# A change to a kernel

A Trainium2 kernel in Tile for eight cores. Each change is traced through the code before it is run; then its result is given, and at the end why.

## The inputs

From the reference program:

~~~python
D_MODEL = 1024
BATCH = 1
SEQ = 1024
DEPTH = 1
CHUNK = 64
D_MIX = D_MODEL
D_A = D_MIX // 2
H_A = 4
C_A = D_A // H_A
MIX_BLOCK = 128
D_B = D_MIX - D_A
HEAD_DIM = 64
H_B = D_B // HEAD_DIM
KV_B = 2
GQA = H_B // KV_B
WINDOW = 128
WIN_CHUNKS = WINDOW // CHUNK
N_BUCKETS = 32
MAX_DISTANCE = 128
IN_WIDTH = 2 * D_A + D_B + 2 * KV_B * HEAD_DIM
D_FF = -(-8 * D_MODEL // (3 * 256)) * 256
EPS = 1e-6
NEG = -1e30
kernel_name = "hybrid_sgu_swa_sink_t5_trunk"
_drawn_inputs = setup_float32
def setup_float32(seed: int = 0) -> dict:
    key = jax.random.key(0)
    ks = jax.random.split(key, 18)
    f32 = jnp.float32
    nrm = lambda k, shape, s: jax.random.normal(k, shape, f32) * s
    return {
        "x": nrm(ks[0], (BATCH, SEQ, D_MODEL), 1.0),
        "mix_norm_g": 1.0 + nrm(ks[1], (DEPTH, D_MODEL), 0.05),
        "w_in": nrm(ks[2], (DEPTH, D_MODEL, IN_WIDTH), D_MODEL ** -0.5),
        "sgu_ln_g": 1.0 + nrm(ks[3], (DEPTH, D_A), 0.05),
        "sgu_ln_b": nrm(ks[4], (DEPTH, D_A), 0.02),
        "sgu_w": nrm(ks[5], (DEPTH, H_A, MIX_BLOCK, MIX_BLOCK), MIX_BLOCK ** -0.5),
        "sgu_b": 1.0 + nrm(ks[6], (DEPTH, H_A, MIX_BLOCK), 0.1),
        "sinks": nrm(ks[7], (DEPTH, H_B), 0.5),
        "rel_bias": nrm(ks[8], (N_BUCKETS, H_B), 0.5),
        "group_norm_g": 1.0 + nrm(ks[9], (DEPTH, D_MIX), 0.05),
        "w_out": nrm(ks[10], (DEPTH, D_MIX, D_MODEL), D_MIX ** -0.5),
        "ffn_norm_g": 1.0 + nrm(ks[11], (DEPTH, D_MODEL), 0.05),
        "w_gate": nrm(ks[12], (DEPTH, D_MODEL, D_FF), D_MODEL ** -0.5),
        "w_up": nrm(ks[13], (DEPTH, D_MODEL, D_FF), D_MODEL ** -0.5),
        "w_down": nrm(ks[14], (DEPTH, D_FF, D_MODEL), D_FF ** -0.5),
        "final_norm_g": 1.0 + nrm(ks[15], (D_MODEL,), 0.05),
    }
def setup_float32(seed=0):
    import zlib
    import numpy as np
    out = dict(_drawn_inputs(seed))
    spreads = {}
    factors = {'sgu_ln_g': 11.454, 'sgu_ln_b': 27.865, 'sinks': 46.696, 'sgu_b': 3.105}
    for name, (base, spread) in spreads.items():
        noise = np.random.default_rng([zlib.crc32(name.encode()), seed]).standard_normal(out[name].shape)
        drawn = base * np.exp(spread * noise) if base else spread * noise
        out[name] = __import__('jax').numpy.asarray(drawn.astype(out[name].dtype))
    for name, factor in factors.items():
        out[name] = (out[name] * factor).astype(out[name].dtype)
    return out
def setup_inputs():
    return {k: jnp.asarray(v).astype(jnp.bfloat16) for k, v in setup_float32(0).items()}
~~~

## The kernel

This version passes the check below.

~~~python
import math
import ml_dtypes
import numpy as np
from concourse import bass, mybir
from concourse.libnrt import PhysicalAddress, get_dma_mask_from_physical, logical_to_physical_core_id
BF = mybir.dt.bfloat16
F32 = mybir.dt.float32
POOL = mybir.EngineType.Pool
ACTF = mybir.ActivationFunctionType
ALU = mybir.AluOpType
AX = mybir.AxisListType
EPS = 1e-6
NF = 11
def input_shard_spec():
    return {
        "w_gate": (None, None, "hbm"),
        "w_up": (None, None, "hbm"),
    }
def core_of(arm, rank):
    log = arm.logical - arm.logical % 8 + rank
    pa = PhysicalAddress.from_phys(logical_to_physical_core_id(log, arm.node_id_4), arm.node_id_4)
    return pa, get_dma_mask_from_physical(arm.pa.phys, pa.phys)
def bucket(rel):
    n = abs(rel)
    if n < 8:
        v = n
    else:
        v = 8 + int(np.float32(np.log(np.float32(n) / np.float32(8))) / np.float32(math.log(16)) * np.float32(8))
        v = min(v, 15)
    return v + (16 if rel > 0 else 0)
def tables():
    bf = ml_dtypes.bfloat16
    tab = np.zeros((128, 448), np.float32)
    tab[:, 0:128] = np.eye(128)
    for q in range(128):
        tab[63 - q % 64, 128 + q] = 1.0
    tab[64, 128:192] = 1.0
    for s in range(191):
        tab[bucket(s - 127), 256 + s] = 8.0
    mask = np.zeros((8, 8, 128), np.float32)
    mask[0, :, :64] = -1e30
    blocks = np.zeros((4, 512), np.float32)
    for h in range(4):
        blocks[h, h * 128:(h + 1) * 128] = 1.0
    return {k: np.ascontiguousarray(v.astype(bf)) for k, v in
            dict(const=tab, mask=mask.reshape(8, 1024), blocks=blocks).items()}
def kernel(tc, ins, outs):
    nc = tc.nc
    out = outs[0]
    groups = [list(range(8))]
    tab = {k: nc.inline_tensor(v, name="tab_" + k) for k, v in tables().items()}
    pid = nc.partition_id()
    h = nc.snap(pid % 2)
    prev = (pid + 7) % 8
    with (
        tc.sbuf_pool(name="sb", bufs=1) as sb,
        tc.psum_pool(name="acc", bufs=6) as pacc,
        tc.psum_pool(name="ptr", bufs=2) as ptr,
        tc.tile_pool(name="dr", bufs=1, space=bass.MemoryType.DRAM) as dr,
    ):
        def S(name, shape, dt=BF, tag=None):
            return sb.tile(shape, dt, name=name, tag=tag or name)
        def acc(name, shape=(128, 512), dt=F32):
            return pacc.tile(list(shape), dt, name=name, tag="acc")
        def trp(name, shape):
            return ptr.tile(list(shape), BF, name=name, tag="tr")
        wz = S("wz", [128, 512])
        nc.vector.memset(wz[:], 0.0)
        eps_t = S("eps_t", [128, 1], F32)
        nc.vector.memset(eps_t[:], EPS)
        x = ins["x"][0]
        win = ins["w_in"][0].rearrange("(k p) c -> p k c", p=128)
        const = S("const", [128, 448])
        nc.scalar.dma_start(out=const[:], in_=tab["const"][:, :])
        ident = const[:, 0:128]
        flip = const[0:65, 128:256]
        onehot = const[0:32, 256:448]
        rb = S("rb", [32, 8])
        nc.scalar.dma_start(out=rb[:], in_=ins["rel_bias"][:, :])
        vec = S("vec", [24, 128])
        nc.scalar.dma_start(out=vec[0:8, :], in_=ins["mix_norm_g"][0].rearrange("(a b) -> a b", b=128))
        nc.scalar.dma_start(out=vec[8:16, :], in_=ins["group_norm_g"][0].rearrange("(a b) -> a b", b=128))
        nc.scalar.dma_start(out=vec[16:24, :], in_=ins["ffn_norm_g"][0].rearrange("(a b) -> a b", b=128))
        lnr = S("lnr", [1, 2, 512])
        nc.gpsimd.dma_start(out=lnr[:, 0, :], in_=ins["sgu_ln_g"][0:1, :])
        nc.gpsimd.dma_start(out=lnr[:, 1, :], in_=ins["sgu_ln_b"][0:1, :])
        sbt = S("sbt", [4, 128])
        nc.gpsimd.dma_start(out=sbt[:], in_=ins["sgu_b"][0])
        blocks = S("blocks", [4, 512])
        nc.gpsimd.dma_start(out=blocks[:], in_=tab["blocks"][:, :])
        warm = S("warm", [128, 1], F32)
        nc.scalar.activation(warm[:], eps_t[:], ACTF.Sqrt)
        xo = S("xo", [128, 1024])
        nc.sync.dma_start(out=xo[:], in_=x[bass.ds(pid * 128, 128), :])
        xh = S("xh", [64, 1024])
        nc.sync.dma_start(out=xh[:], in_=x[bass.ds(prev * 128 + 64, 64), :])
        wkv = S("wkv", [128, 8, 256])
        nc.sync.dma_start(out=wkv[:, 0:4, :], in_=win[:, 0:4, 1536:1792])
        nc.sync.dma_start(out=wkv[:, 4:8, :], in_=win[:, 4:8, 1536:1792])
        wq = S("wq", [128, 8, 512])
        nc.sync.dma_start(out=wq[:, :, 0:256], in_=win[:, :, 1024:1280])
        nc.sync.dma_start(out=wq[:, :, 256:512], in_=win[:, :, 1280:1536])
        biasu = S("biasu", [65, 8, 128])
        tsb = S("tsb", [8, 192])
        td = dr.tile([8, 192], BF, name="td")
        wva = S("wva", [128, 8, 512])
        wone = S("wone", [1, 128])
        nc.vector.memset(wone[:], 1.0)
        def spin(n, name):
            t = acc(name)
            for _ in range(n):
                nc.tensor.matmul(t[:], wz[:, 0:128], wz[:], start=True, stop=True)
        spin(3, "spin0")
        tps = acc("tps", [8, 192])
        nc.tensor.matmul(tps[:], rb[:], onehot, start=True, stop=True)
        nc.vector.tensor_copy(tsb[:], tps[:])
        nc.gpsimd.dma_start(out=td[:], in_=tsb[:])
        tda = td[:]
        nc.sync.dma_start(out=biasu[0:64, :, :], in_=bass.AP(tda.tensor, tda.offset, [[1, 64], [192, 8], [1, 128]]))
        nc.sync.dma_start(out=biasu[64:65, :, :].rearrange("p a b -> p (a b)"), in_=tab["mask"][bass.ds(pid, 1), :])
        sink = S("sink", [128, 8])
        nc.sync.dma_start(out=sink[:], in_=ins["sinks"][0:1, :].to_broadcast([128, 8]))
        nc.sync.dma_start(out=wva[:, 0:4, :], in_=win[:, 0:4, 512:1024])
        nc.sync.dma_start(out=wva[:, 4:8, :], in_=win[:, 4:8, 512:1024])
        sw = S("sw", [128, 4, 128])
        nc.sync.dma_start(out=sw[:], in_=ins["sgu_w"][0].rearrange("h p q -> p h q"))
        wu = S("wu", [128, 8, 512])
        nc.sync.dma_start(out=wu[:, 0:4, :], in_=win[:, 0:4, 0:512])
        nc.sync.dma_start(out=wu[:, 4:8, :], in_=win[:, 4:8, 0:512])
        wo = S("wo", [128, 8, 1024])
        wov = ins["w_out"][0].rearrange("(k p) c -> p k c", p=128)
        nc.sync.dma_start(out=wo[:, 4:8, :], in_=wov[:, 4:8, :])
        nc.sync.dma_start(out=wo[:, 0:4, 0:512], in_=wov[:, 0:4, 0:512])
        nc.sync.dma_start(out=wo[:, 0:4, 512:1024], in_=wov[:, 0:4, 512:1024])
        wgv = ins["w_gate"][0].rearrange("(k p) c -> p k c", p=128)
        wupv = ins["w_up"][0].rearrange("(k p) c -> p k c", p=128)
        chunks = [(0, 2), (2, 4), (4, 6), (6, 8), (8, 11)]
        wg, wup = [], []
        for i, (a, b) in enumerate(chunks):
            if i < 4:
                tg = S(f"wg{i}", [128, 8, (b - a) * 128])
                tu = S(f"wup{i}", [128, 8, (b - a) * 128])
            else:
                tg = S(f"wg{i}", [128, 8, 512], tag="wq")[:, :, 0:(b - a) * 128]
                tu = S(f"wup{i}", [128, 8, 512], tag="wva")[:, :, 0:(b - a) * 128]
            wg.append(tg)
            wup.append(tu)
        def load_chunk(i):
            a, b = chunks[i]
            nc.sync.dma_start(out=wg[i][:] if i < 4 else wg[i], in_=wgv[:, :, a * 128:b * 128])
            nc.sync.dma_start(out=wup[i][:] if i < 4 else wup[i], in_=wupv[:, :, a * 128:b * 128])
        load_chunk(0)
        load_chunk(1)
        wdn = [S(f"wdn{i}", [128, NF, 512]) for i in range(2)]
        gfin = S("gfin", [128, 512])
        gfin2 = S("gfin2", [128, 256])
        def load_rest():
            for i in range(2, len(chunks)):
                load_chunk(i)
            for i in range(2):
                row = h * 1408 if i == 0 else (1 - h) * 1408
                src = ins["w_down"][0][bass.ds(row, 1408), :].rearrange("(j p) (e b c) -> p j e b c", p=128, e=2, b=2)
                for ja, jb in ((0, 6), (6, 11)):
                    for e in range(2):
                        nc.sync.dma_start(out=wdn[i][:, ja:jb, e * 256:(e + 1) * 256],
                                          in_=src[:, ja:jb, e, bass.ds(h, 1), :].squeeze(2))
            fg = ins["final_norm_g"][:].rearrange("(e b c) -> b e c", e=2, b=2)[bass.ds(h, 1)]
            for e in range(2):
                nc.sync.dma_start(out=gfin[:, e * 256:(e + 1) * 256], in_=fg[:, e].to_broadcast([128, 256]))
                nc.sync.dma_start(out=gfin2[e * 64:(e + 1) * 64, :], in_=fg[:, e].to_broadcast([64, 256]))
        gat0 = S("gat0", [128, 4, 2, 512])
        gat1 = S("gat1", [128, 4, 2, 256])
        gat2 = S("gat2", [128, 4, 2, 256])
        gst0, gst1, gst2 = [S(f"gst{i}", [128, 4, 2], F32) for i in range(3)]
        h2T = S("h2T", [128, 2, 8, 128])
        res = S("res", [128, 2, 512])
        rbc = S("rbc", [128, 2, 128], F32)
        ones = S("ones", [128, 128], F32)
        nc.gpsimd.memset(ones[:], 1.0)
        gT = S("gT", [128, NF, 256])
        gP = S("gP", [128, NF, 256])
        nc.gpsimd.memset(gat0[:].rearrange("p a b c -> p (a b c)").bitcast(F32), 1.0)
        for t in (gat1, gat2):
            nc.gpsimd.memset(t[:].rearrange("p a b c -> p (a b c)").bitcast(F32), 1.0)
        for t in (gst0, gst1, gst2):
            nc.vector.memset(t[:], 1.0)
        fold = S("fold", [128, 128], F32)
        for c in range(2):
            nc.vector.tensor_tensor(fold[:, c * 64:(c + 1) * 64], ident[:, 0:64], ident[:, 64:128], ALU.add)
        mhalf = S("mhalf", [128, 4], F32)
        nc.vector.memset(mhalf[:], -0.5)
        scr = S("scr", [128, 1024])
        def rsqrt(name, src, width=1, scale=None, parts=128):
            t = S(name + "_e", [parts, width], F32)
            nc.vector.tensor_scalar(t[:], src, scale, EPS, ALU.mult, ALU.add)
            r = S(name + "_r", [parts, width], F32)
            nc.gpsimd.tensor_tensor(r[:], t[:], mhalf[0:parts, 0:width], ALU.pow)
            return r
        def x_norm(name, src, parts):
            ss = S(name + "_ss", [parts, 1], F32)
            nc.scalar.activation(scr[0:parts, :], src, ACTF.Square, accum_out=ss[:])
            rt = S(name + "_rt", [parts, 1], F32)
            nc.scalar.activation(rt[:], ss[:], ACTF.Sqrt, bias=eps_t[0:parts, :], scale=1.0 / 1024)
            r = S(name + "_r", [parts, 1], F32)
            nc.vector.reciprocal(r[:], rt[:])
            xn = S(name + "_n", [parts, 1024])
            nc.vector.tensor_scalar(xn[:], src, r[:], None, ALU.mult)
            return xn
        with (
            tc.collective(
                replica_groups=groups,
                shared_outs=[gat0[:], gat1[:], gat2[:], gst0[:], gst1[:], gst2[:], h2T[:], rbc[:], res[:], gP[:]],
                sems=11,
            ) as cc,
            tc.manual_schedule(engines={mybir.EngineType.PE, mybir.EngineType.Activation, mybir.EngineType.DVE}),
        ):
            sem_h, sem_r, sem_g0, sem_g1, sem_g2, sem_o0, sem_o1, sem_o2, sem_s0, sem_s1, sem_s2 = cc.sems
            vps = trp("vps", [128, 24])
            nc.tensor.transpose(vps[:], vec[:], ident[0:24, 0:24])
            cols = S("cols", [128, 24], F32)
            def gcols(a, n, w):
                return cols[:, a:a + n].unsqueeze(2).to_broadcast([128, n, w])
            nc.vector.tensor_copy(cols[:], vps[:])
            lnps = [acc(f"lnps{i}") for i in range(2)]
            lngb = S("lngb", [128, 2, 512])
            for i in range(2):
                nc.tensor.matmul(lnps[i][:], wone[:], lnr[:, i, :], start=True, stop=True)
            spin(4, "spin1")
            xon = x_norm("xo", xo[:], 128)
            xhn = x_norm("xh", xh[:], 64)
            nc.scalar.activation(warm[:], eps_t[:], ACTF.Exp)
            for i in range(2):
                nc.scalar.copy(lngb[:, i, :], lnps[i][:])
            hT = S("hT", [128, 8, 192])
            for n in range(2):
                tp = trp(f"xoT{n}", [128, 4, 128])
                for k in range(4):
                    nc.tensor.transpose(tp[:, k, :], xon[:, (n * 4 + k) * 128:(n * 4 + k + 1) * 128], ident)
                nc.vector.tensor_tensor(hT[:, n * 4:n * 4 + 4, 64:192], tp[:], gcols(n * 4, 4, 128), ALU.mult)
            tph = trp("xhT", [128, 8, 64])
            for k in range(8):
                nc.tensor.transpose(tph[:, k, :], xhn[:, k * 128:(k + 1) * 128], ident[0:64, 0:64])
            nc.vector.tensor_tensor(hT[:, :, 0:64], tph[:], gcols(0, 8, 64), ALU.mult)
            vw = S("vw", [128, 2, 2, 65])
            nc.gpsimd.memset(vw[:], 1.0)
            def v_proj(c):
                vp = acc(f"vp{c}", [128, 128])
                for k in range(8):
                    nc.tensor.matmul(vp[:], hT[:, k, c * 64:c * 64 + 128], wkv[:, k, 128:256],
                                     start=(k == 0), stop=(k == 7))
                nc.scalar.copy(vw[:, c, :, 0:64], vp[:].rearrange("p (g d) -> p g d", g=2))
            v_proj(1)
            kps = acc("kps", [128, 192])
            for k in range(8):
                nc.tensor.matmul(kps[:], wkv[:, k, 0:128], hT[:, k, :], start=(k == 0), stop=(k == 7))
            kT = S("kT", [128, 2, 192])
            nc.vector.tensor_copy(kT[:, 0, :], kps[:])
            qT = S("qT", [128, 4, 128])
            def q_proj(n):
                qps = acc(f"qps{n}", [128, 2, 128])
                for t in range(2):
                    for k in range(8):
                        c0 = (n * 2 + t) * 128
                        nc.tensor.matmul(qps[:, t, :], wq[:, k, c0:c0 + 128], hT[:, k, 64:192],
                                         start=(k == 0), stop=(k == 7))
                nc.vector.tensor_copy(qT[:, n * 2:n * 2 + 2, :], qps[:])
            q_proj(0)
            ksw = acc("ksw", [128, 192])
            for c in range(2):
                nc.tensor.matmul(ksw[c * 64:(c + 1) * 64, :], ident[:, (1 - c) * 64:(2 - c) * 64], kT[:, 0, :],
                                 start=True, stop=True, skip_group_check=True)
            nc.vector.tensor_copy(kT[:, 1, :], ksw[:])
            L = [acc(f"L{r}", [128, 4, 128]) for r in range(2)]
            bview = biasu[:].rearrange("p (t r) c -> p r t c", r=2)
            sview = sink[:].rearrange("p (t r) -> p r t", r=2)
            for r in range(2):
                nc.tensor.matmul(L[r][:], flip, bview[:, r], start=True, stop=False, skip_group_check=True)
            q_proj(1)
            for r in range(2):
                ps = slice(r * 64, (r + 1) * 64)
                for t in range(4):
                    for c in range(2):
                        nc.tensor.matmul(
                            L[r][c * 64:(c + 1) * 64, t, :], qT[ps, t, c * 64:(c + 1) * 64],
                            kT[ps, (t // 2) ^ r, c * 64:c * 64 + 128],
                            start=False, stop=(t == 3), skip_group_check=True)
            v_proj(0)
            mx = S("mx", [128, 2, 4], F32)
            m = S("m", [128, 2, 4], F32)
            nm = S("nm", [128, 2, 4], F32)
            sm = S("sm", [128, 2, 4], F32)
            p = S("p", [128, 8, 128])
            es = S("es", [128, 2, 4], F32)
            for r in range(2):
                nc.vector.reduce_max(mx[:, r, :], L[r][:], axis=AX.X)
                nc.vector.scalar_tensor_tensor(m[:, r, :], mx[:, r, :], 0.125, sview[:, r, :], ALU.mult, ALU.max)
                nc.vector.tensor_scalar(nm[:, r, :], m[:, r, :], -1.0, None, ALU.mult)
                for t in range(4):
                    hd = r * 4 + t
                    nc.scalar.activation(p[:, hd, :], L[r][:, t, :], ACTF.Exp,
                                         bias=nm[:, r, t:t + 1], scale=0.125)
            nc.vector.tensor_tensor(sm[:], sview, m[:], ALU.subtract)
            nc.scalar.activation(es[:], sm[:], ACTF.Exp)
            vaps = acc("vaps")
            for k in range(8):
                nc.tensor.matmul(vaps[:], hT[:, k, 64:192], wva[:, k, :], start=(k == 0), stop=(k == 7))
            vg = S("vg", [128, 512], F32)
            nc.scalar.activation(vg[:], vaps[:], ACTF.Gelu_apprx_tanh)
            pT = S("pT", [128, 8, 128])
            for r in range(2):
                ptp = trp(f"ptp{r}", [128, 4, 128])
                for t in range(4):
                    nc.tensor.transpose(ptp[:, t, :], p[:, r * 4 + t, :], ident)
                nc.vector.tensor_copy(pT[:, r * 4:(r + 1) * 4, :], ptp[:])
            ups = acc("ups")
            swT = S("swT", [128, 4, 128])
            swp = trp("swp", [128, 4, 128])
            for k in range(4):
                nc.tensor.transpose(swp[:, k, :], sw[:, k, :], ident)
            nc.vector.tensor_copy(swT[:], swp[:])
            nc.vector.memset(swT[64:128, :, 0:64], 0.0)
            def u_proj(ka, kb):
                for k in range(ka, kb):
                    nc.tensor.matmul(ups[:], hT[:, k, 64:192], wu[:, k, :], start=(k == 0), stop=(k == 7))
            u_proj(0, 4)
            den = S("den", [128, 8], F32)
            rden = S("rden", [128, 8], F32)
            yb = S("yb", [128, 512])
            yps = [acc(f"yps{g}", [128, 4, 65]) for g in range(2)]
            for hd in range(8):
                for c in range(2):
                    nc.tensor.matmul(yps[hd // 4][c * 64:(c + 1) * 64, hd % 4, :],
                                     pT[:, (hd % 2) * 4 + hd // 2, c * 64:(c + 1) * 64],
                                     vw[:, c, hd // 4, :], start=True, stop=True, skip_group_check=True)
            u_proj(4, 8)
            def y_evac(g):
                hs = slice(g * 4, g * 4 + 4)
                nc.vector.tensor_tensor(den[:, hs].rearrange("p (t r) -> p t r", r=2),
                                        yps[g][:, :, 64].rearrange("p (t r) -> p t r", r=2),
                                        es[:].rearrange("p r t -> p t r")[:, g * 2:g * 2 + 2], ALU.add)
                nc.vector.reciprocal(rden[:, hs], den[:, hs])
                nc.vector.tensor_tensor(yb[:, g * 256:(g + 1) * 256].rearrange("p (h c) -> p h c", c=64),
                                        yps[g][:, :, 0:64], rden[:, hs].unsqueeze(2).to_broadcast([128, 4, 64]), ALU.mult)
            y_evac(0)
            st = S("st", [128, 6], F32)
            nc.vector.bn_stats(st[:], vg[:])
            mv = S("mv", [128, 2], F32)
            nc.vector.bn_aggr(mv[:], st[:])
            rln = rsqrt("ln", mv[:, 1:2], scale=1.0)
            y_evac(1)
            yT = S("yT", [128, 8, 128])
            def transpose_group(base, name, src):
                t = trp(name, [128, 4, 128])
                for k in range(4):
                    nc.tensor.transpose(t[:, k, :], src[:, k * 128:(k + 1) * 128], ident)
                nc.vector.tensor_tensor(yT[:, base:base + 4, :], t[:], gcols(8 + base, 4, 128), ALU.mult)
            def group_rstd(name, src):
                ss = S(name + "_ss", [128, 1], F32)
                nc.scalar.activation(scr[:, 0:512], src, ACTF.Square, accum_out=ss[:])
                return rsqrt(name, ss[:], scale=1.0 / 512)
            vn = S("vn", [128, 512], F32)
            nc.vector.scalar_tensor_tensor(vn[:], vg[:], mv[:, 0:1], lngb[:, 0, :], ALU.subtract, ALU.mult)
            vn3 = S("vn3", [128, 512])
            nc.vector.scalar_tensor_tensor(vn3[:], vn[:], rln[:], lngb[:, 1, :], ALU.mult, ALU.add)
            transpose_group(4, "ybT", yb)
            spin(4, "spin2")
            ug = S("ug", [128, 512], F32)
            nc.scalar.activation(ug[:], ups[:], ACTF.Gelu_apprx_tanh)
            rb_ = group_rstd("gb", yb[:])
            tmid = S("tmid", [128, 1024], F32)
            opb = [acc(f"opb{n}") for n in range(2)]
            def out_b(n):
                sl = slice(n * 512, (n + 1) * 512)
                for k in range(4, 8):
                    nc.tensor.matmul(opb[n][:], yT[:, k, :], wo[:, k, sl], start=(k == 4), stop=(k == 7))
                nc.vector.scalar_tensor_tensor(tmid[:, sl], opb[n][:], rb_[:], xo[:, sl], ALU.mult, ALU.add)
            mixp = acc("mixp")
            nc.tensor.matmul(mixp[:], sbt[:], blocks[:], start=True, stop=False, skip_group_check=True)
            for k in range(4):
                nc.tensor.matmul(mixp[:, k * 128:(k + 1) * 128], swT[:, k, :], vn3[:, k * 128:(k + 1) * 128],
                                 start=False, stop=(k == 3), skip_group_check=True)
            ya = S("ya", [128, 512])
            nc.vector.tensor_tensor(ya[:], mixp[:], ug[:], ALU.mult)
            ra_ = group_rstd("ga", ya[:])
            yat = trp("yaT", [128, 4, 128])
            for k in range(4):
                nc.tensor.transpose(yat[:, k, :], ya[:, k * 128:(k + 1) * 128], ident)
            nc.vector.tensor_tensor(yT[:, 0:4, :], yat[:], gcols(8, 4, 128), ALU.mult)
            out_b(0)
            out_b(1)
            x1b = S("x1b", [128, 1024])
            ss2 = S("ss2", [128, 2], F32)
            opa = [acc(f"opa{n}") for n in range(2)]
            tx = []
            for n in range(2):
                sl = slice(n * 512, (n + 1) * 512)
                for k in range(4):
                    nc.tensor.matmul(opa[n][:], yT[:, k, :], wo[:, k, sl], start=(k == 0), stop=(k == 3))
            for n in range(2):
                sl = slice(n * 512, (n + 1) * 512)
                nc.vector.scalar_tensor_tensor(x1b[:, sl], opa[n][:], ra_[:], tmid[:, sl], ALU.mult, ALU.add)
                nc.scalar.activation(scr[:, sl], x1b[:, sl], ACTF.Square, accum_out=ss2[:, n:n + 1])
                t = trp(f"h2T{n}", [128, 4, 128])
                for k in range(4):
                    c0 = (n * 4 + k) * 128
                    nc.tensor.transpose(t[:, k, :], x1b[:, c0:c0 + 128], ident)
                tx.append(t)
            for n in range(2):
                nc.vector.tensor_tensor(h2T[:, 0, n * 4:(n + 1) * 4, :], tx[n][:], gcols(16 + n * 4, 4, 128), ALU.mult)
            def to_partner(msgs, sem):
                for arm in tc.SwitchCoreId([POOL], n=128):
                    s = arm.logical % 2
                    pa, mask = core_of(arm, (arm.logical % 8) ^ 1)
                    for dst, src, buf in msgs(s):
                        cc.remote_dma(dst, src, remote_sem=sem, pid=pa.pnc, routing_id=pa.rid, dma_engine_mask=mask)
                    cc.wait_inc(sem, len(msgs(s)) * mask.bit_count(), acquire=[m[2] for m in msgs(s)])
            to_partner(lambda s: [(h2T[:, 1], h2T[:, 0], h2T[:, 1])], sem_h)
            s2 = S("s2", [128, 1], F32)
            nc.vector.tensor_tensor(s2[:], ss2[:, 0:1], ss2[:, 1:2], ALU.add)
            r2 = rsqrt("f", s2[:], scale=1.0 / 1024)
            diag = S("diag", [128, 128], F32)
            nc.vector.tensor_scalar(diag[:], ident, r2[:], None, ALU.mult)
            def own_scale():
                rps = acc("rps", [128, 128])
                nc.tensor.matmul(rps[:], ones[:], diag[:], start=True, stop=True)
                nc.vector.tensor_copy(rbc[:, 0, :], rps[:])
                x1v = x1b[:].rearrange("p (e b c) -> p b e c", e=2, b=2)
                resv = res[:].rearrange("p s (e c) -> p s e c", e=2)
                nc.vector.tensor_copy(resv[:, bass.ds(h, 1)].squeeze(1), x1v[:, bass.ds(h, 1)].squeeze(1))
                resp = S("resp", [128, 512])
                nc.vector.tensor_copy(resp[:].rearrange("p (e c) -> p e c", e=2), x1v[:, bass.ds(1 - h, 1)].squeeze(1))
                to_partner(lambda s: [(rbc[:, 1], rbc[:, 0], rbc[:, 1]),
                                      (res[:, s], resp[:], res[:, 1 - s])], sem_r)
                for t in wg[2:] + wup[2:] + wdn:
                    nc.vector.memset(t[0:1, 0, 0:1], 0.0)
                load_rest()
            sends = {3: (0, 4, sem_g0), 7: (4, 8, sem_g1), 10: (8, 11, sem_g2)}
            where = {f: (i, (f - a) * 128) for i, (a, b) in enumerate(chunks) for f in range(a, b)}
            gss = [S(f"gs{i}", [128, 256], F32) for i in range(3)]
            uss = [S(f"us{i}", [128, 256]) for i in range(3)]
            sgs = [S(f"sg{i}", [128, 256]) for i in range(3)]
            gus = {}
            def gate_up(f, part):
                i, c0 = where[f]
                if f not in gus:
                    gus[f] = acc(f"gu{f}", [128, 2, 2, 128])
                for j, w in enumerate((wg[i], wup[i])):
                    for k in range(8):
                        if part is None:
                            o, rhs = gus[f][:, j], h2T[:, :, k, :]
                        else:
                            o, rhs = gus[f][:, j, part, :], h2T[:, part, k, :]
                        nc.tensor.matmul(o, w[:, k, c0:c0 + 128], rhs, start=(k == 0), stop=(k == 7),
                                         skip_group_check=True)
            def activate(f):
                gu, gs, us, sg = gus[f], gss[f % 3], uss[f % 3], sgs[f % 3]
                rb2 = rbc[:].rearrange("p a b -> p (a b)")
                nc.vector.tensor_tensor(gs[:], gu[:, 0].rearrange("p a b -> p (a b)"), rb2, ALU.mult)
                nc.scalar.activation(sg[:], gs[:], ACTF.Silu)
                nc.vector.tensor_tensor(us[:], gu[:, 1].rearrange("p a b -> p (a b)"), rb2, ALU.mult)
                nc.vector.tensor_tensor(gT[:, f, bass.ds(h * 128, 128)], sg[:, 0:128], us[:, 0:128], ALU.mult)
                nc.vector.tensor_tensor(gT[:, f, bass.ds((1 - h) * 128, 128)], sg[:, 128:256], us[:, 128:256], ALU.mult)
            gate_up(0, 0)
            gate_up(1, 0)
            own_scale()
            gate_up(0, 1)
            activate(0)
            gate_up(1, 1)
            activate(1)
            for f in range(2, NF):
                gate_up(f, None)
                activate(f)
                if f in sends:
                    fa, fb, sem = sends[f]
                    for arm in tc.SwitchCoreId([POOL], n=128):
                        pa, mask = core_of(arm, (arm.logical % 8) ^ 1)
                        cc.remote_dma(gP[:, fa:fb, :], gT[:, fa:fb, :], remote_sem=sem, pid=pa.pnc,
                                      routing_id=pa.rid, dma_engine_mask=mask)
                        cc.wait_inc(sem, mask.bit_count(), acquire=[gP[:, fa:fb, :]])
            nc.scalar.activation(warm[:], eps_t[:], ACTF.Sqrt)
            def to_root(msgs):
                for arm in tc.SwitchCoreId([POOL], n=128):
                    r = arm.logical % 8
                    if r:
                        pa, mask = core_of(arm, 0)
                        for dst, src, sem in msgs:
                            cc.remote_dma(dst(r // 2, r % 2), src, remote_sem=sem,
                                          pid=pa.pnc, routing_id=pa.rid, dma_engine_mask=mask)
            def gathered(waits):
                for arm in tc.SwitchCoreId([POOL], n=128):
                    if arm.logical % 8 == 0:
                        n = 0
                        for q in range(1, 8):
                            src = core_of(arm, q)[0]
                            n += get_dma_mask_from_physical(src.phys, arm.pa.phys).bit_count()
                        for sem, msgs, buf in waits:
                            cc.wait_inc(sem, n * msgs, acquire=[buf])
            def final_rstd(name, tot):
                rt = S(name + "_rt", [128, 4], F32)
                nc.scalar.activation(rt[:], tot, ACTF.Sqrt, bias=eps_t[:], scale=1.0 / 1024)
                rf = S(name + "_rf", [128, 4], F32)
                nc.vector.reciprocal(rf[:], rt[:])
                return rf
            ss3 = S("ss3", [128, 2], F32)
            for e in range(2):
                cs = slice(e * 256, (e + 1) * 256)
                dps = acc(f"dps0{e}", [128, 256])
                nc.tensor.matmul(dps[:], ident, res[:, 0, cs], start=True, stop=False)
                for i, g in enumerate((gT, gP)):
                    for j in range(NF):
                        nc.tensor.matmul(dps[:], g[:, j, 0:128], wdn[i][:, j, cs],
                                         start=False, stop=(i == 1 and j == NF - 1))
                nc.scalar.activation(scr[:, 0:256], dps[:], ACTF.Square, accum_out=ss3[:, e:e + 1])
                nc.vector.tensor_tensor(gat0[:, 0, 0, cs], dps[:], gfin[:, cs], ALU.mult)
                if e == 0:
                    to_root([(lambda a, b: gat0[:, a, b, 0:256], gat0[:, 0, 0, 0:256], sem_o0)])
            nc.vector.tensor_tensor(gst0[:, 0, 0:1], ss3[:, 0:1], ss3[:, 1:2], ALU.add)
            to_root([(lambda a, b: gst0[:, a, b:b + 1], gst0[:, 0, 0:1], sem_s0),
                     (lambda a, b: gat0[:, a, b, 256:512], gat0[:, 0, 0, 256:512], sem_o0)])
            gathered([(sem_s0, 1, gst0[:]), (sem_o0, 2, gat0[:])])
            def finish0():
                outt = S("outt", [128, 4, 1024], tag="wo0")
                tot = S("tot0", [128, 4], F32)
                nc.vector.tensor_tensor(tot[:], gst0[:, :, 0], gst0[:, :, 1], ALU.add)
                rf = final_rstd("f0", tot[:])
                for a in range(4):
                    src = gat0[:, a].rearrange("p b (e c) -> p b e c", e=2)
                    dst = outt[:, a, :].rearrange("p (e b c) -> p b e c", e=2, b=2)
                    if a == 1:
                        nc.scalar.activation(dst, src, ACTF.Copy, scale=rf[:, a:a + 1])
                    else:
                        nc.vector.tensor_scalar(dst, src, rf[:, a:a + 1], None, ALU.mult)
                with tc.If(pid == 0):
                    for a in (0, 2, 1, 3):
                        nc.sync.dma_start(out=out[0, a * 256:a * 256 + 128, :], in_=outt[:, a, :])
            def finish1(q):
                outq = S(f"outq{q}", [128, 4, 2, 256], tag=f"outq{q}")
                fps = acc(f"fps{q}", [128, 8])
                gs = (gst1, gst2)[q]
                nc.tensor.matmul(fps[:], fold[:], gs[:].rearrange("p a b -> p (a b)"), start=True, stop=True)
                tot = S(f"tot1{q}", [128, 4], F32)
                nc.vector.reduce_sum(tot[:], fps[:].rearrange("p (a b) -> p a b", b=2), axis=AX.X)
                rf = final_rstd(f"f1{q}", tot[:])
                ga = (gat1, gat2)[q]
                for a in (3, 0, 1, 2):
                    if a == 3:
                        nc.scalar.activation(outq[:, a], ga[:, a], ACTF.Copy, scale=rf[:, a:a + 1])
                    else:
                        nc.vector.tensor_scalar(outq[:, a], ga[:, a], rf[:, a:a + 1], None, ALU.mult)
                rows = out[0].rearrange("(a s q r) (e f) -> s q e r a f", s=2, q=2, r=64, e=2)
                with tc.If(pid == 0):
                    for e in range(2):
                        nc.sync.dma_start(out=rows[1, q, e],
                                          in_=outq[e * 64:(e + 1) * 64].rearrange("p a b c -> p a (b c)"))
            for q in range(2):
                dps = acc(f"dps1{q}", [128, 256])
                for e in range(2):
                    nc.tensor.matmul(dps[e * 64:(e + 1) * 64, :], ident[:, q * 64:(q + 1) * 64],
                                     res[:, 1, e * 256:(e + 1) * 256], start=True, stop=False, skip_group_check=True)
                for i, g in enumerate((gT, gP)):
                    for j in range(NF):
                        for e in range(2):
                            nc.tensor.matmul(dps[e * 64:(e + 1) * 64, :], g[:, j, 128 + q * 64:192 + q * 64],
                                             wdn[i][:, j, e * 256:(e + 1) * 256],
                                             start=False, stop=(i == 1 and j == NF - 1), skip_group_check=True)
                sem, ssem = ((sem_o1, sem_s1), (sem_o2, sem_s2))[q]
                gs, ga = ((gst1, gat1), (gst2, gat2))[q]
                nc.scalar.activation(scr[:, 0:256], dps[:], ACTF.Square, accum_out=gs[:, 0, 0:1])
                nc.vector.tensor_tensor(ga[:, 0, 0, :], dps[:], gfin2[:], ALU.mult)
                to_root([(lambda a, b: gs[:, a, b:b + 1], gs[:, 0, 0:1], ssem),
                         (lambda a, b: ga[:, a, b, :], ga[:, 0, 0, :], sem)])
                gathered([(ssem, 1, gs[:]), (sem, 1, ga[:])])
                if q == 0:
                    finish0()
                else:
                    finish1(0)
                    finish1(1)
~~~

## The check

Each version is built for the chip and then run in the instruction-level simulator with its race detector on. The run must end, and the outputs must be finite and agree with the reference within bounds. A version can fail by a data race, a semaphore race, a deadlock, NaN or inf, wrong values, a read of memory that it has not written, or a refusal by the build. The simulator fills memory that was never written with NaN and refuses most reads of bytes that still belong to an earlier tile. Tile gives a tile its slot at its first write; tiles of one tag take their slots in the order in which the code first writes them, while other ready work may be reordered; a deadlock over slots is found when the kernel is built.

## Change 1, to the kernel above

~~~diff
--- before.py
+++ after.py
@@ -77,13 +77,12 @@
         onehot = const[0:32, 256:448]
         rb = S("rb", [32, 8])
         nc.scalar.dma_start(out=rb[:], in_=ins["rel_bias"][:, :])
-        vec = S("vec", [24, 128])
-        nc.scalar.dma_start(out=vec[0:8, :], in_=ins["mix_norm_g"][0].rearrange("(a b) -> a b", b=128))
-        nc.scalar.dma_start(out=vec[8:16, :], in_=ins["group_norm_g"][0].rearrange("(a b) -> a b", b=128))
-        nc.scalar.dma_start(out=vec[16:24, :], in_=ins["ffn_norm_g"][0].rearrange("(a b) -> a b", b=128))
         lnr = S("lnr", [1, 2, 512])
         nc.gpsimd.dma_start(out=lnr[:, 0, :], in_=ins["sgu_ln_g"][0:1, :])
         nc.gpsimd.dma_start(out=lnr[:, 1, :], in_=ins["sgu_ln_b"][0:1, :])
+        vec2 = S("vec2", [16, 128])
+        nc.gpsimd.dma_start(out=vec2[0:8, :], in_=ins["group_norm_g"][0].rearrange("(a b) -> a b", b=128))
+        nc.gpsimd.dma_start(out=vec2[8:16, :], in_=ins["ffn_norm_g"][0].rearrange("(a b) -> a b", b=128))
         sbt = S("sbt", [4, 128])
         nc.gpsimd.dma_start(out=sbt[:], in_=ins["sgu_b"][0])
         blocks = S("blocks", [4, 512])
@@ -94,12 +93,11 @@
         nc.sync.dma_start(out=xo[:], in_=x[bass.ds(pid * 128, 128), :])
         xh = S("xh", [64, 1024])
         nc.sync.dma_start(out=xh[:], in_=x[bass.ds(prev * 128 + 64, 64), :])
+        vec = S("vec", [8, 128])
+        nc.sync.dma_start(out=vec[:], in_=ins["mix_norm_g"][0].rearrange("(a b) -> a b", b=128))
         wkv = S("wkv", [128, 8, 256])
         nc.sync.dma_start(out=wkv[:, 0:4, :], in_=win[:, 0:4, 1536:1792])
         nc.sync.dma_start(out=wkv[:, 4:8, :], in_=win[:, 4:8, 1536:1792])
-        wq = S("wq", [128, 8, 512])
-        nc.sync.dma_start(out=wq[:, :, 0:256], in_=win[:, :, 1024:1280])
-        nc.sync.dma_start(out=wq[:, :, 256:512], in_=win[:, :, 1280:1536])
         biasu = S("biasu", [65, 8, 128])
         tsb = S("tsb", [8, 192])
         td = dr.tile([8, 192], BF, name="td")
@@ -114,7 +112,10 @@
         tps = acc("tps", [8, 192])
         nc.tensor.matmul(tps[:], rb[:], onehot, start=True, stop=True)
         nc.vector.tensor_copy(tsb[:], tps[:])
-        nc.gpsimd.dma_start(out=td[:], in_=tsb[:])
+        nc.sync.dma_start(out=td[:], in_=tsb[:])
+        wq = S("wq", [128, 8, 512])
+        nc.sync.dma_start(out=wq[:, :, 0:256], in_=win[:, :, 1024:1280])
+        nc.sync.dma_start(out=wq[:, :, 256:512], in_=win[:, :, 1280:1536])
         tda = td[:]
         nc.sync.dma_start(out=biasu[0:64, :, :], in_=bass.AP(tda.tensor, tda.offset, [[1, 64], [192, 8], [1, 128]]))
         nc.sync.dma_start(out=biasu[64:65, :, :].rearrange("p a b -> p (a b)"), in_=tab["mask"][bass.ds(pid, 1), :])
@@ -215,17 +216,17 @@
             tc.manual_schedule(engines={mybir.EngineType.PE, mybir.EngineType.Activation, mybir.EngineType.DVE}),
         ):
             sem_h, sem_r, sem_g0, sem_g1, sem_g2, sem_o0, sem_o1, sem_o2, sem_s0, sem_s1, sem_s2 = cc.sems
-            vps = trp("vps", [128, 24])
-            nc.tensor.transpose(vps[:], vec[:], ident[0:24, 0:24])
+            vps = trp("vps", [128, 8])
+            nc.tensor.transpose(vps[:], vec[:], ident[0:8, 0:8])
             cols = S("cols", [128, 24], F32)
             def gcols(a, n, w):
                 return cols[:, a:a + n].unsqueeze(2).to_broadcast([128, n, w])
-            nc.vector.tensor_copy(cols[:], vps[:])
+            nc.vector.tensor_copy(cols[:, 0:8], vps[:])
             lnps = [acc(f"lnps{i}") for i in range(2)]
             lngb = S("lngb", [128, 2, 512])
             for i in range(2):
                 nc.tensor.matmul(lnps[i][:], wone[:], lnr[:, i, :], start=True, stop=True)
-            spin(4, "spin1")
+            spin(2, "spin1")
             xon = x_norm("xo", xo[:], 128)
             xhn = x_norm("xh", xh[:], 64)
             nc.scalar.activation(warm[:], eps_t[:], ACTF.Exp)
@@ -313,6 +314,9 @@
                     nc.tensor.transpose(ptp[:, t, :], p[:, r * 4 + t, :], ident)
                 nc.vector.tensor_copy(pT[:, r * 4:(r + 1) * 4, :], ptp[:])
             ups = acc("ups")
+            vps2 = trp("vps2", [128, 16])
+            nc.tensor.transpose(vps2[:], vec2[:], ident[0:16, 0:16])
+            nc.vector.tensor_copy(cols[:, 8:24], vps2[:])
             swT = S("swT", [128, 4, 128])
             swp = trp("swp", [128, 4, 128])
             for k in range(4):
@@ -341,19 +345,14 @@
                 nc.vector.reciprocal(rden[:, hs], den[:, hs])
                 nc.vector.tensor_tensor(yb[:, g * 256:(g + 1) * 256].rearrange("p (h c) -> p h c", c=64),
                                         yps[g][:, :, 0:64], rden[:, hs].unsqueeze(2).to_broadcast([128, 4, 64]), ALU.mult)
-            y_evac(0)
             st = S("st", [128, 6], F32)
             nc.vector.bn_stats(st[:], vg[:])
             mv = S("mv", [128, 2], F32)
             nc.vector.bn_aggr(mv[:], st[:])
             rln = rsqrt("ln", mv[:, 1:2], scale=1.0)
+            y_evac(0)
             y_evac(1)
             yT = S("yT", [128, 8, 128])
-            def transpose_group(base, name, src):
-                t = trp(name, [128, 4, 128])
-                for k in range(4):
-                    nc.tensor.transpose(t[:, k, :], src[:, k * 128:(k + 1) * 128], ident)
-                nc.vector.tensor_tensor(yT[:, base:base + 4, :], t[:], gcols(8 + base, 4, 128), ALU.mult)
             def group_rstd(name, src):
                 ss = S(name + "_ss", [128, 1], F32)
                 nc.scalar.activation(scr[:, 0:512], src, ACTF.Square, accum_out=ss[:])
@@ -362,10 +361,13 @@
             nc.vector.scalar_tensor_tensor(vn[:], vg[:], mv[:, 0:1], lngb[:, 0, :], ALU.subtract, ALU.mult)
             vn3 = S("vn3", [128, 512])
             nc.vector.scalar_tensor_tensor(vn3[:], vn[:], rln[:], lngb[:, 1, :], ALU.mult, ALU.add)
-            transpose_group(4, "ybT", yb)
-            spin(4, "spin2")
             ug = S("ug", [128, 512], F32)
             nc.scalar.activation(ug[:], ups[:], ACTF.Gelu_apprx_tanh)
+            ybt = trp("ybT", [128, 4, 128])
+            for k in range(4):
+                nc.tensor.transpose(ybt[:, k, :], yb[:, k * 128:(k + 1) * 128], ident)
+            for k in range(4):
+                nc.scalar.activation(yT[:, 4 + k, :], ybt[:, k, :], ACTF.Copy, scale=cols[:, 12 + k:13 + k])
             rb_ = group_rstd("gb", yb[:])
             tmid = S("tmid", [128, 1024], F32)
             opb = [acc(f"opb{n}") for n in range(2)]
@@ -373,7 +375,8 @@
                 sl = slice(n * 512, (n + 1) * 512)
                 for k in range(4, 8):
                     nc.tensor.matmul(opb[n][:], yT[:, k, :], wo[:, k, sl], start=(k == 4), stop=(k == 7))
-                nc.vector.scalar_tensor_tensor(tmid[:, sl], opb[n][:], rb_[:], xo[:, sl], ALU.mult, ALU.add)
+            spin(2, "spin2")
+            out_b(0)
             mixp = acc("mixp")
             nc.tensor.matmul(mixp[:], sbt[:], blocks[:], start=True, stop=False, skip_group_check=True)
             for k in range(4):
@@ -381,13 +384,17 @@
                                  start=False, stop=(k == 3), skip_group_check=True)
             ya = S("ya", [128, 512])
             nc.vector.tensor_tensor(ya[:], mixp[:], ug[:], ALU.mult)
-            ra_ = group_rstd("ga", ya[:])
             yat = trp("yaT", [128, 4, 128])
             for k in range(4):
                 nc.tensor.transpose(yat[:, k, :], ya[:, k * 128:(k + 1) * 128], ident)
-            nc.vector.tensor_tensor(yT[:, 0:4, :], yat[:], gcols(8, 4, 128), ALU.mult)
-            out_b(0)
+            nc.vector.tensor_tensor(yT[:, 0:2, :], yat[:, 0:2], gcols(8, 2, 128), ALU.mult)
+            for k in range(2, 4):
+                nc.scalar.activation(yT[:, k, :], yat[:, k, :], ACTF.Copy, scale=cols[:, 8 + k:9 + k])
+            ra_ = group_rstd("ga", ya[:])
             out_b(1)
+            for n in range(2):
+                sl = slice(n * 512, (n + 1) * 512)
+                nc.vector.scalar_tensor_tensor(tmid[:, sl], opb[n][:], rb_[:], xo[:, sl], ALU.mult, ALU.add)
             x1b = S("x1b", [128, 1024])
             ss2 = S("ss2", [128, 2], F32)
             opa = [acc(f"opa{n}") for n in range(2)]
@@ -399,14 +406,17 @@
             for n in range(2):
                 sl = slice(n * 512, (n + 1) * 512)
                 nc.vector.scalar_tensor_tensor(x1b[:, sl], opa[n][:], ra_[:], tmid[:, sl], ALU.mult, ALU.add)
-                nc.scalar.activation(scr[:, sl], x1b[:, sl], ACTF.Square, accum_out=ss2[:, n:n + 1])
                 t = trp(f"h2T{n}", [128, 4, 128])
                 for k in range(4):
                     c0 = (n * 4 + k) * 128
                     nc.tensor.transpose(t[:, k, :], x1b[:, c0:c0 + 128], ident)
                 tx.append(t)
+            for k in range(4):
+                nc.scalar.activation(h2T[:, 0, k, :], tx[0][:, k, :], ACTF.Copy, scale=cols[:, 16 + k:17 + k])
+            nc.vector.tensor_tensor(h2T[:, 0, 4:8, :], tx[1][:], gcols(20, 4, 128), ALU.mult)
             for n in range(2):
-                nc.vector.tensor_tensor(h2T[:, 0, n * 4:(n + 1) * 4, :], tx[n][:], gcols(16 + n * 4, 4, 128), ALU.mult)
+                sl = slice(n * 512, (n + 1) * 512)
+                nc.scalar.activation(scr[:, sl], x1b[:, sl], ACTF.Square, accum_out=ss2[:, n:n + 1])
             def to_partner(msgs, sem):
                 for arm in tc.SwitchCoreId([POOL], n=128):
                     s = arm.logical % 2
@@ -519,7 +529,7 @@
                      (lambda a, b: gat0[:, a, b, 256:512], gat0[:, 0, 0, 256:512], sem_o0)])
             gathered([(sem_s0, 1, gst0[:]), (sem_o0, 2, gat0[:])])
             def finish0():
-                outt = S("outt", [128, 4, 1024], tag="wo0")
+                outt = S("outt", [128, 4, 1024], tag="wu")
                 tot = S("tot0", [128, 4], F32)
                 nc.vector.tensor_tensor(tot[:], gst0[:, :, 0], gst0[:, :, 1], ALU.add)
                 rf = final_rstd("f0", tot[:])
~~~

### Trace

1. The hunks in diff order.
- `vec` loses rows 8..23. A new `vec2` [16,128] takes group_norm_g in rows 0:8 and ffn_norm_g in rows 8:16, on the gpsimd queue.
- `vec` becomes [8,128], loaded on sync after `xh`. The `wq` allocation and loads leave that place.
- The `td` store goes from gpsimd to sync, with the `wq` loads behind it and then the `biasu` read.
- `vps` is [128,8] and fills `cols[:, 0:8]`. `spin1` drops to 2 trips.
- `vps2` [128,16], tag "tr", fills `cols[:, 8:24]` before `swp`.
- `y_evac(0)` moves behind `rln`. `transpose_group` and the old `spin2` go.
- `ybt` is transposed after `ug` and evacuated by four ScalarE copies.
- `out_b` loses its evacuation. `spin2` (2 trips) and `out_b(0)` precede `mixp`.
- `yat` is evacuated by DVE (k 0,1) and ScalarE (k 2,3). `ra_` follows. `tmid` is formed after `out_b(1)`.
- `h2T` is evacuated by ScalarE for `tx[0]` and DVE for `tx[1]`. The two squares come last.
- `outt` takes tag "wu".

2. Gains. Are the column numbers still right? Transposing `vec` gives mix gains in columns 0..7. `vps2` column j goes to `cols` 8+j, so group_norm_g is in 8..15 and ffn_norm_g in 16..23, as before. Uses: yb k=0 reads `cols[:, 12:13]` and k=3 reads 15; the removed call used `gcols(8 + 4, 4, 128)`, the same four. ya reads 8,9 through `gcols(8, 2, 128)`, then 10 and 11 through `8 + k`. `h2T` reads 16..19 through `16 + k`, then 20..23. Every index matches.

3. Is any column read before it is written? The `hT` products use `gcols(0..7)`, written from `vps`. Columns 8..23 are first read by the ScalarE copies of `ybt`, which stand after `nc.vector.tensor_copy(cols[:, 8:24], vps2[:])` in the code, so a dependency on that write exists. `vec2` has both 8-row halves loaded before the transpose. No NaN column remains.

4. Legality. `vps` is 8 bf16 elements per partition, `vps2` is 16: even runs from the start of a bank, so the pairwise transpose writes in the Trainium skill's PSUM page land each element at its own address. The identities `ident[0:8, 0:8]` and `ident[0:16, 0:16]` match the 8 and 16 input partitions. The ScalarE copies read bf16 PSUM, write bf16 SBUF and take a [128,1] fp32 pointer scale, which the ScalarE page allows. `yat[:, 0:2]` is [128,2,128], as is `gcols(8, 2, 128)`. All legal.

5. The sync queue. Could the `td` store block something it needs? It waits for `tsb`, copied from `tps`, whose inputs `rb` and `const` come over the scalar queue; `spin0` needs only `wz`. None depends on a load queued behind the store. Does the `biasu` read wait for the store, now that both sit on one queue? The Trainium skill's DMA page says queue order does not order a read behind an earlier write, so a completion wait is required. `td` is a pool tile written through `td[:]` and read through an AP on `tda.tensor`; that is a recorded read-after-write, and DMA completion is tracked on its own processors, apart from the issuing engine. The data edge therefore carries a wait.

6. Tag order. `wq` is still first written before `wg4`, which shares its tag, because `load_rest` and its memsets come in `own_scale`. `outt` on tag "wu": `wu` is 8×512×2 = 8192 bytes, `outt` is 4×1024×2 = 8192 bytes. Last `wu` reads are the `u_proj(4, 8)` matmuls; `outt` is first written in `finish0`, after the gate, up and down phases. The slot wait points backwards only. Space falls by 8 KiB with tag "wo0" gone, while `vec2` adds at most a few hundred bytes.

7. The "tr" tag with two slots: vps, xoT0, xoT1, xhT, ptp0, ptp1, vps2, swp, ybT, yaT, h2T0, h2T1.
- vps2 needs ptp0 out, by the DVE copy to `pT` that precedes the `cols` copy.
- swp needs ptp1 out. ybT needs vps2 out, by the `cols` copy; yaT needs swp out, by the `swT` copy, both earlier on DVE.
- h2T0 needs ybT out: four ScalarE copies after `ug`, behind no later PE work.
- h2T1 needs yaT out: the DVE product and two ScalarE copies, all ahead of `x1b`.
No wait reaches a later instruction.

8. The three manually ordered engines, run from `yps`. PE: yps, `u_proj(4, 8)`, ybT, spin2, opb0, mixp, yaT, opb1, opa0, opa1, h2T0, h2T1. DVE: statistics, `rln`, y_evac 0 and 1, vn, vn3, the `gb` scaling, ya, yT[0:2], the `ga` scaling, tmid twice, x1b twice, the h2T product. ScalarE: ug, yT 4..7, `gb` square, yT 2,3, `ga` square, h2T copies, squares.
- ybT waits for y_evac; ScalarE's yT 4..7 wait for ybT; opb0 waits for them.
- DVE's `gb` scaling waits for the `gb` square, which needs only the copies and yb. mixp waits for vn3, ahead of that scaling.
- ya waits for mixp and ug; yaT for ya; the `ga` scaling for its square; opb1 needs nothing of `ga`.
- tmid waits for opb0, opb1 and `rb_`; x1b for opa and `ra_`.
The graph has no cycle.

9. The six "acc" slots. Does holding both opb tiles longer starve a later tile? When opa1 is first written, live tiles are at most opb0, opb1, opa0, opa1 and perhaps mixp, whose reader `ya` already precedes yaT. ups, yps0 and yps1 are released by ug and y_evac. Then gu0, gu1 and rps follow, after the opb tiles go with tmid and the opa tiles with x1b. At spin2, yps and ups need only work already ahead of it. Six suffice.

10. A PSUM collision on `yat`? DVE reads `yat[:, 0:2]` and ScalarE `yat[:, 2:4]` in one bank with disjoint columns. The Trainium skill's PSUM page counts reads against reads as a collision on bank × quadrant, so the two need an order. The bank tracker serializes any same-bank pair of two engines within one tensor, read pairs included, which orders them. `tx[0]` and `tx[1]` are separate tiles padded to separate banks, so ScalarE and DVE do not meet there.

11. Message sources. `to_partner` with `sem_h` follows both writers of `h2T[:, 0]`: ScalarE k 0..3, DVE k 4..7, so all 8 slices are filled. Semaphore counts are untouched. `ss2` is filled by both squares before the `s2` add in code order. `scr` rewrites stay on ScalarE.

12. Weighing. No certain fault came out. The riskiest access is the split read of `yat` by two engines, closed by the same-bank serialization; next is `td` written and read on one sync queue, closed by the completion wait on the tile's data edge. The forecast is that the version passes.

Verdict before the run: it passes the check (chance of passing: 88 in 100).

### Result

The version passed the check.

## Why change 1 passed

A near version was refused by the build:

~~~text
ValueError: Not enough space for pool "sb" with 208.03125 kb per partition, max_allocated=0 in MemoryType.SB. There was 207.8740234375 kb per partition left
Pool allocated at kernel.py:70
~~~

From that version to this one:

~~~diff
--- before.py
+++ after.py
@@ -530,5 +530,5 @@
             gathered([(sem_s0, 1, gst0[:]), (sem_o0, 2, gat0[:])])
             def finish0():
-                outt = S("outt", [128, 4, 1024], tag="wo0")
+                outt = S("outt", [128, 4, 1024], tag="wu")
                 tot = S("tot0", [128, 4], F32)
                 nc.vector.tensor_tensor(tot[:], gst0[:, :, 0], gst0[:, :, 1], ALU.add)
~~~

The version holds because `outt = S("outt", [128, 4, 1024], tag="wu")` takes no space of its own. The place it could most easily have broken is the size of pool "sb".

A pool slot costs its bytes on every partition, however few partitions the tile names. `vec` keeps 128 bf16 columns, 256 bytes, although it shrinks from 24 rows to 8. `vec2 = S("vec2", [16, 128])` therefore adds a full 256 bytes, 0.25 KiB.

The near version kept `tag="wo0"`, a tag no other tile uses, and was refused: 208.03125 KiB wanted, 207.8740234375 left, an excess of about 0.157 KiB. Without `vec2` that total is 207.78125 KiB, which fits with about 0.093 KiB to spare; so the earlier kernel fitted with the same tag.

`outt` holds 4 × 1024 × 2 = 8192 bytes, as does `wu`, [128, 8, 512]. Sharing brings the need to 200.03125 KiB. The share is safe because the `u_proj(4, 8)` matmuls, the last readers of `wu`, precede `finish0` in the code, and the slot passes on only after its accessors.

The rule on tags comes from the language; the limit comes from the message.

The trace in hindsight. The forecast was right. Step 6 decided it: "Space falls by 8 KiB with tag "wo0" gone", against a growth that recounts to exactly 256 bytes for `vec2`. It also named the last reads of `wu` and the first write of `outt`, which makes the sharing safe. It did not show that the old tag would have been refused; only the near version's message shows that.

One detail of step 6 is loose: `finish0` is called at `q == 0`, so the down matmuls into `dps11` still come after it in the code. The last reads of `wu` stand ahead of both, so the share is safe all the same.

The result settles, in the simulator, the order of the `td` store and the `biasu` read in step 5 and, when the kernel is built, the slot order in steps 7 to 9. The split read of `yat` in step 10 rests on the same-bank order that Tile adds; nothing shown says that the check tests two reads of one bank. On the chip none of these is run. Step 12 placed the chief risk at `yat`; the near run shows space was the tight point.

To carry over. When a tile is split in two to load its rows on different queues, count each new tag at its full bytes per partition, since fewer rows save nothing. When a tile moves to another tag to make room, compare both sizes and find the old tile's last reader.
